# A change to a kernel

A Trainium2 kernel in raw Bass. Each change is traced through the code before it is run; then its result is given, and at the end why.

## The inputs

From the reference program:

~~~python
D_MODEL = 1024
BATCH = 1
SEQ = 1024
DEPTH = 2
DEC_BATCH = 8
DEC_SEQ = 1
PAST_LEN = 4096
PAGE_SIZE = 128
HEAD_DIM = 64
ROT_DIM = HEAD_DIM // 4
ROPE_THETA = 500000.0
DILATED_GROUPS = ((128, 1), (512, 4), (2048, 16))
N_GROUPS_A = len(DILATED_GROUPS)
N_HEADS_A = D_MODEL // HEAD_DIM
N_HEADS_B = D_MODEL // HEAD_DIM
N_KV_HEADS_B = 2
GQA_B = N_HEADS_B // N_KV_HEADS_B
WINDOW_B = 128
BLOCK_B = 128
D_FF = 2816
CONV_W = 3
N_MIXERS = 2
N_LAYERS_A = (DEPTH + 1) // 2
N_LAYERS_B = DEPTH // 2
ALPHA = (2.0 * DEPTH) ** 0.25
BETA = (8.0 * DEPTH) ** -0.25
LN_EPS = 1e-5
NEG_INF = -1e30
SCALE = 1.0 / math.sqrt(HEAD_DIM)
kernel_name = "hybrid_dilated_swa_sink_convffn_step"
~~~

The reference program's inputs, by name, type and shape:

~~~text
x_prompt: float32 [1, 1024, 1024]
x_sample: float32 [8, 1, 1024]
cache_a1: float32 [1, 8, 2, 128, 16, 64]
cache_a2: float32 [1, 8, 2, 512, 16, 64]
cache_a3: float32 [1, 8, 2, 2048, 16, 64]
cache_b: float32 [1, 8, 2, 128, 2, 64]
state_ffn: float32 [2, 8, 2, 2816]
w_qkv_a: float32 [1, 1024, 9216]
w_o_a: float32 [1, 1024, 1024]
w_qkv_b: float32 [1, 1024, 1280]
b_qkv_b: float32 [1, 1280]
sinks_b: float32 [1, 16]
w_o_b: float32 [1, 1024, 1024]
b_o_b: float32 [1, 1024]
w_up: float32 [2, 1024, 5632]
conv_w: float32 [2, 3, 2816]
conv_b: float32 [2, 2816]
w_down: float32 [2, 2816, 1024]
ln_g: float32 [2, 2, 1024]
ln_b: float32 [2, 2, 1024]
~~~

## The kernel

This version passes the check below. Parts that the changes do not touch are left out, as marked.

~~~python
import math
from contextlib import ExitStack
import numpy as np
import concourse.bass as bass
from concourse import mybir
F32 = mybir.dt.float32
F32R = mybir.dt.float32r
ALU = mybir.AluOpType
ACT = mybir.ActivationFunctionType
AX_X = mybir.AxisListType.X
P = 128
D = 1024
SEQ = 1024
NS = 8
T = SEQ + NS
PAST = 4096
HD = 64
# ... lines 18 to 21 left out
NG = len(GROUPS)
DIL = [d for _, d in GROUPS]
NKV_B = 2
GQA_B = NH // NKV_B
DFF = 2816
ALPHA = (2.0 * 2) ** 0.25
LN_EPS = 1e-5
SCALE = 1.0 / math.sqrt(HD)
BIG = 1e30
KT = D // P
PAIRS = NH // 2
QT = SEQ // P
FT = DFF // P
CHUNKS = ((0, 352), (352, 352), (704, T - 704))
NCH = len(CHUNKS)
CW = 352
KEYS = 128
def f32(ap):
    return ap.bitcast(F32)
def need(eng, sem, count):
    if isinstance(count, int) and count <= 0:
        return
    eng.wait_ge(sem, count)
# ... lines 45 to 62 left out
    pe.matmul(out, w_hi, x_hi, start=first, stop=False)
    pe.matmul(out, w_hi, x_lo, start=False, stop=False)
    return pe.matmul(out, w_lo, x_hi, start=False, stop=last)
# ... lines 66 to 87 left out
def pair_tokens(ap, g, s):
    if g == 0:
        return ap[:, 2 * P * s:2 * P * (s + 1)].rearrange("p (i q) -> p i q", i=2)
    if g == 1:
        return class_major(ap, g)[:, s, :].rearrange("p (i q) -> p i q", i=2)
# ... lines 93 to 99 stand in the diff
        def sb(name, shape, dt=F32):
            return ctx.enter_context(nc.sbuf_tensor("a_" + name, shape, dt))
        def ps(name):
            return ctx.enter_context(nc.psum_tensor("a_" + name, [P, 512], F32))
        def sem(name):
            return semaphore(nc, "a_" + name, sems)
# ... lines 106 to 117 left out
        sp = sb("sp", [P, 2, 2, 2, 2 * P])
# ... lines 119 to 134 left out
        with ExitStack() as lent:
# ... lines 136 to 139 left out
            kq_hi[0] = sb_lent("kq_hi0", [P, 2, SEQ])
            kq_lo[0] = sb_lent("kq_lo0", [P, 2, SEQ])
        units_kv = sb("units_kv", [P, 8, KT, P])
        gb = [ps(f"gemm{i}") for i in range(2)]
        s_bank = [ps(f"scores{i}") for i in range(2)]
# ... lines 145 to 151 stand in the diff
        kq_out = [sem("kq_out0"), sem("kq_out1")]
        s_vout, s_vtr, s_vhi, s_vlo = (sem(x) for x in ("vout", "vtr", "vhi", "vlo"))
        s_scores, s_masked, s_probs, s_ptr, s_pthi, s_ptlo, s_pv, s_oev = (
            sem(x) for x in ("scores", "masked", "probs", "ptr", "pthi", "ptlo", "pv", "oev"))
        s_sttr, s_stcp, s_stout, s_srin, s_dve, s_dd, s_mw, s_f, s_fb, s_fbm, s_fbr, s_oout = (
            sem(x) for x in ("sttr", "stcp", "stout", "srin", "dve", "dd", "mw", "f", "fb", "fbm", "fbr", "oout"))
        s_dcon, s_dvs, s_lden, s_ddiag, s_qz, s_gz, s_qbd, s_key, s_val = (
            sem("d_" + x) for x in ("con", "vs", "last_den", "diag", "qz", "gz", "qbd", "key", "val"))
        s_dmin, s_dexp, s_dstep, s_dnorm, s_dtr, s_dpts, s_dn, s_dfin, s_dpn, s_dom, s_dot = (
            sem("d_" + x) for x in ("min", "exp", "step", "norm", "tr", "pts", "dn", "fin", "pn", "om", "ot"))
# ... lines 162 to 175 left out
        ot, ot2 = (turned_sp[:, a:a + 64].rearrange("p (m s) -> p m s", m=PAIRS) for a in (960, 1024))
# ... lines 177 to 210 left out
        def fetch_stats(queue, q, arrived, *which):
            need(queue, s_stout, q * 16)
            for w in which:
                src = dram["st_scr"][w * 48:(w + 1) * 48, :].rearrange("(g h j) i -> g (h j i)", g=NG, h=2)
                queue.dma_start(sr[:, w, 0, :], src[0].rearrange("(r i) -> r i", i=P)).then_inc(arrived, 16)
                for h in range(2):
                    row = src[1, h * SEQ:(h + 1) * SEQ].rearrange("(c b j i) -> b j c i", c=4, b=2, i=32)
                    for b in range(2):
                        queue.dma_start(
                            sr[8 * h + 4 * b:8 * h + 4 * b + 4, w, 1, :].rearrange("j (c i) -> j c i", c=4),
                            row[b]).then_inc(arrived, 16)
                    row = src[2, h * SEQ:(h + 1) * SEQ].rearrange("(c j i) -> j c i", c=16, i=8)
                    queue.dma_start(sr[8 * h:8 * h + 8, w, 2, :].rearrange("j (c i) -> j c i", c=16),
# ... lines 224 to 230 stand in the diff
        def _(sp_e):
            def load_block(b):
                need(sp_e, s_wlo, b - 1)
# ... lines 234 to 249 stand in the diff
                for dst, src in pieces[2 * u:2 * u + 2]:
                    sp_e.dma_start(dst, src).then_inc(s_roll, 16)
            def load_unit(i):
# ... lines 253 to 264 left out
                else:
                    src = dram[f"cache{g}"][b, 1].rearrange("(k s) f -> k s f", s=DIL[g])[:, 0, :]
# ... lines 267 to 300 left out
            for k in range(len(units) // 2 + RD, len(units)):
                load_unit(k)
# ... lines 303 to 310 stand in the diff
        @block.scalar
        def _(act):
            def split_w(b):
                act.wait_ge(w_in[b % 2], 16 * (b // 2 + 1))
                need(act, s_gemm, 3 * (b - 1))
# ... lines 316 to 322 stand in the diff
                need(act, s_stout, 16 * (q - 1))
# ... lines 324 to 338 left out
            def evacuate_o(u):
# ... lines 340 to 344 left out
                for h in range(2):
                    rows = slice(HD * h, HD * h + HD)
                    src = pv_bank[rows, :].rearrange("p (i x q) -> p i x q", i=2, x=2)[:, :, h, :]
# ... lines 348 to 430 left out
        def _(pool):
# ... lines 432 to 434 left out
            def turn(i1, r):
# ... lines 436 to 445 left out
                pool.tensor_tensor(qp[:, r % 2, 0:width], rot[:, 0:width], qp[:, r % 2, 0:width],
                                   ALU.add).then_inc(s_qp, 1)
# ... lines 448 to 450 left out
                hi = class_tiles(kq_hi[i1 % 2][:, r // 3, :], g1)[:, :, a:b]
                lo = class_tiles(kq_lo[i1 % 2][:, r // 3, :], g1)[:, :, a:b]
                pool.tensor_tensor(lo, class_major(qp[:, r % 2, 0:n], g1), f32(hi), ALU.subtract).then_inc(s_kqlo, 1)
            split_w(0)
# ... lines 455 to 461 stand in the diff
                        turn(i + 1, r)
# ... lines 463 to 485 left out
        def _(dve):
# ... lines 487 to 536 left out
            def mask_scores(u):
# ... lines 538 to 540 left out
                for j in range(2):
                    w0 = first_key(u, j)
                    for h in range(2):
# ... lines 544 to 546 left out
                        dve.tensor_tensor_reduce(out=sp[:, u % 2, j, h, w0:],
                                                 in0=s_bank[h][:, 2 * P * j + w0:2 * P * (j + 1)], in1=mk,
                                                 scale=1.0, scalar=3.0e38, op0=ALU.add, op1=ALU.min,
# ... lines 550 to 652 left out
        def _(pe):
# ... lines 654 to 683 left out
            def weigh_values(u):
# ... lines 685 to 688 left out
                for j in range(2):
                    need(pe, s_ptlo, 2 * u + j + 1)
                    b0 = first_key(u, j) // P
                    for b in range(b0, 2):
                        kt = 2 * s + j - 1 + b
# ... lines 694 to 830 left out
N_STAGES = 2 * NCH
# ... lines 832 to 839 left out
def stage_of(kind, c):
    return c if kind == "o" else NCH + c
def stage_end(stage):
    return KT * (stage + 1) if stage < NCH else NCH * KT + FFN_BLOCKS * (stage - NCH + 1)
NORM = [("mean", 0, 0), ("center", 0, 0), ("square", 0, 0)]
NORM += [x for k in (1, 2, 3) for x in (("center", k, k), ("square", k, k), ("add", k, k + 1))]
# ... lines 846 to 851 stand in the diff
        return end + 2 + (10 if stage == 2 else 0)
    if stage == 0:
        return end + 2 + at
    if what == "affine":
        at += 0.5
    return (26, 50)[stage - 1] + int(2 * at) if stage < NCH else end + 2 + int(2 * at)
def norm_steps(b):
    for stage in range(N_STAGES - 1):
# ... lines 860 to 866 stand in the diff
    slots = trunk_slots()
    with ctx:
        def sb(name, shape, dt=F32):
            return ctx.enter_context(nc.sbuf_tensor(f"t{layer}_" + name, shape, dt))
        def sem(name):
            return semaphore(nc, f"t{layer}_" + name, sems)
        banks = [ctx.enter_context(nc.psum_tensor(f"t{layer}_bank{i}", [P, 512], F32)) for i in range(8)]
        g_bank, u_bank, z_bank, mean_bank, var_bank = banks[0:2], banks[2:4], banks[4:6], banks[6], banks[7]
        h_hi = sb("h_hi", [P, FT, CW], F32R)
        h_lo = sb("h_lo", [P, FT, CW], F32R)
# ... lines 877 to 880 left out
        zt = sb("zt", [P, 3, CW])
        sq = sb("sq", [P, 2, CW])
        sums = sb("sums", [P, CW])
        sums2 = sb("sums2", [P, 2, CW])
        rstd = sb("rstd", [P, CW])
        gbuf = sb("gbuf", [P, 2, CW + 2])
        acc = sb("acc", [P, 3, CW])
        hist = sb("hist", [P, FT, 2])
        gtail = sb("gtail", [P, FT, 2 + NS])
        state = sb("state", [P, FT, 2, NS])
        taps = sb("taps", [P, FT, 4])
        ln = sb("ln", [P, 2, 2, KT])
        bias = sb("bias", [P, KT])
# ... lines 894 to 908 stand in the diff
            return KT * stage_of(kind, c) + m
        def block_of(kind, c, m, j):
            if kind == "o":
                return KT * c + m
            base = NCH * KT + FFN_BLOCKS * c
# ... lines 914 to 922 left out
        def tile_due(b):
            for lag in (0, 2):
                tile = tile_before(b - lag)
                if tile and RES_LAG[stage_of(*tile[:2])] == lag:
# ... lines 927 to 937 stand in the diff
        block = ctx.enter_context(nc.Block())
        @block.sync
        def _(sp):
            def source(kind, m, j):
                if kind == "o":
                    return dram["w_o"][m]
# ... lines 944 to 964 stand in the diff
                load_w(b)
                if b == 3:
# ... lines 967 to 974 stand in the diff
                    need(sp, s_y, KT * (NCH + store_y + 1))
                    sp.dma_start(dram["yT"].rearrange("(m p) t -> p m t", p=P)[:, :, off:off + n],
                                 z[:, (NCH + store_y) % 2, :, 0:n]).then_inc(s_out, 16)
            need(sp, s_save, NCH * FT)
            sp.dma_start(dram["gT"][layer], gtail[:, :, :]).then_inc(s_out, 16)
# ... lines 980 to 986 stand in the diff
        @block.scalar
        def _(act):
            def split(b):
                cols = slice(0, pieces(b) * P)
# ... lines 991 to 999 stand in the diff
                need(act, s_blk, b)
                need(act, s_zx, zi - 2)
                if kind == "o":
                    act.activation(zt[:, zi % 3, 0:n], z_bank[m % 2][:, 0:n], ACT.Identity,
                                   bias=bias[:, m:m + 1]).then_inc(s_ze, 1)
                else:
                    act.copy(zt[:, zi % 3, 0:n], z_bank[m % 2][:, 0:n]).then_inc(s_ze, 1)
            def silu(c, m):
                n = CHUNKS[c][1]
                act.wait_ge(s_conv, unit(c, m) + 1)
                act.activation(acc[:, unit(c, m) % 3, 0:n], acc[:, unit(c, m) % 3, 0:n], ACT.Silu).then_inc(s_silu, 1)
# ... lines 1011 to 1020 left out
            def squares(stage, k):
                n, zz = CHUNKS[stage % NCH][1], z[:, stage % 2]
                act.wait_ge(s_zc, 4 * stage + k + 1)
                if k == 0:
                    need(act, s_red, 4 * stage)
# ... lines 1026 to 1033 stand in the diff
                need(act, s_norm, 4 * stage)
                act.activation(rstd[:, 0:n], var_bank[:, 0:n], ACT.Sqrt, bias=eps[:, 0:1]).then_inc(s_sd, 1)
            def high_x(stage, k):
# ... lines 1037 to 1042 stand in the diff
                    else:
                        act.activation(x_hi[:, m, off:off + n], z[:, stage % 2, m, 0:n], ACT.Identity,
                                       scale=ln[:, part, 0, m:m + 1], bias=ln[:, part, 1, m:m + 1]).then_inc(s_xhi, 1)
            def norm(stage, what, k):
                if what == "square":
                    squares(stage, k)
                if what == "dev":
# ... lines 1050 to 1058 stand in the diff
                kind, c, m, j = slots[b]
                if b + 2 < N_BLOCKS:
                    split(b + 2)
# ... lines 1062 to 1069 stand in the diff
                    gate_rows(b, c, m)
                    if m > 0:
                        silu(c, m - 1)
                if kind == "d" and m == 0 and j == 0:
                    silu(c, FT - 1)
                    high_h(c, FT - 2)
                if kind == "d" and m == 0 and j == 1:
                    high_h(c, FT - 1)
                if b == 8:
                    act.wait_ge(s_const, 48)
# ... lines 1080 to 1086 stand in the diff
            pool.memset(hist[:, :, :], 0.0).then_inc(s_set, 1)
            pool.memset(mean_w[:, :], 1.0 / D).then_inc(s_set, 1)
            pool.memset(eps[:, :], LN_EPS).then_inc(s_set, 1)
            def split(b):
                cols = slice(0, pieces(b) * P)
                pool.wait_ge(s_whi, b + 1)
                pool.tensor_tensor(w_lo[:, b % RING, cols], raw[:, b % RING, cols],
                                   f32(w_hi[:, b % RING, cols]), ALU.subtract).then_inc(s_wlo[0], 1)
            def add_z(kind, c, m):
# ... lines 1096 to 1098 left out
                zi, n, zp = z_index(kind, c, m), CHUNKS[c][1], stage % 2
# ... lines 1100 to 1104 left out
                first = z[:, zp, 0, 0:n] if m == 1 else sums[:, 0:n]
                pool.tensor_tensor(sums[:, 0:n], first, z[:, zp, m, 0:n], ALU.add).then_inc(s_add, 1)
            def low_h(c, m):
                n = CHUNKS[c][1]
                pool.wait_ge(s_hhi, unit(c, m) + 1)
                pool.tensor_tensor(h_lo[:, m, 0:n], acc[:, unit(c, m) % 3, 0:n], f32(h_hi[:, m, 0:n]),
# ... lines 1111 to 1116 stand in the diff
                        pool.tensor_scalar(z[:, zp, m, 0:n], z[:, zp, m, 0:n], ln[:, part, 0, m:m + 1],
                                           ln[:, part, 1, m:m + 1], ALU.mult, ALU.add).then_inc(s_y, 1)
            split(0)
            for b in range(N_BLOCKS):
# ... lines 1121 to 1144 left out
                if kind == "d" and m == 0 and j == 1:
                    low_h(c, FT - 1)
                if b == 8:
                    pool.wait_ge(s_const, 48)
# ... lines 1149 to 1155 stand in the diff
            def split(b):
                cols = slice(0, pieces(b) * P)
# ... lines 1158 to 1166 stand in the diff
                stage = stage_of(kind, c)
                dst = z[:, stage % 2, m, 0:n]
                if m % 2 == 0 and stage >= 2:
                    if stored(stage - 2):
                        dve.wait_ge(s_out, 16 * (stage - 2 - NCH + 1))
                    else:
                        dve.wait_ge(s_ln, 4 * (stage - 2) + m // 2 + 1)
                dve.wait_ge(s_ze, zi + 1)
                dve.scalar_tensor_tensor(out=dst, in0=f32(x_hi[:, m, off:off + n]), scalar=ALPHA,
                                         in1=zt[:, zi % 3, 0:n], op0=ALU.mult, op1=ALU.add).then_inc(s_zx, 1)
# ... lines 1177 to 1201 left out
            def gate(b, c, m):
# ... lines 1203 to 1205 left out
                dve.tensor_tensor(a[:, 0:n], a[:, 0:n], u_bank[m % 2][:, 0:n], ALU.mult).then_inc(s_mul, 1)
            def center(stage, k):
                n = CHUNKS[stage % NCH][1]
                zz = two(z[:, stage % 2], k, n)
                dve.wait_ge(s_mean, stage + 1)
                dve.tensor_tensor(zz, zz, mean_bank[:, 0:n].unsqueeze(1).broadcast_to((P, 2, n)),
                                  ALU.subtract).then_inc(s_zc, 1)
            def add_squares(stage, k):
# ... lines 1214 to 1220 stand in the diff
                dve.tensor_tensor(sums2[:, 0, 0:n], sums2[:, 0, 0:n], sums2[:, 1, 0:n], ALU.add).then_inc(s_red, 1)
            def inverse(stage):
                n = CHUNKS[stage % NCH][1]
                dve.wait_ge(s_sd, stage + 1)
                dve.reciprocal(rstd[:, 0:n], rstd[:, 0:n]).then_inc(s_rstd, 1)
            def scale(stage, k):
                n = CHUNKS[stage % NCH][1]
                zz = two(z[:, stage % 2], k, n)
                dve.wait_ge(s_rstd, stage + 1)
                dve.tensor_tensor(zz, zz, rstd[:, 0:n].unsqueeze(1).broadcast_to((P, 2, n)),
                                  ALU.mult).then_inc(s_norm, 1)
# ... lines 1232 to 1236 left out
            def norm(stage, what, k):
# ... lines 1238 to 1249 left out
            def sample_rows():
                taps_of = lambda i: taps[:, :, i].unsqueeze(2).broadcast_to((P, FT, NS))
                old, new = state[:, :, 0, :], state[:, :, 1, :]
                dve.wait_ge(s_const, 48)
                dve.tensor_tensor(old, old, taps_of(0), ALU.mult).then_inc(s_cv, 1)
                dve.wait_ge(s_cv, 1)
                dve.tensor_tensor(old, old, taps_of(3), ALU.add)
                dve.tensor_tensor(new, new, taps_of(1), ALU.mult).then_inc(s_cv, 1)
# ... lines 1258 to 1273 stand in the diff
                        gate(b - 1, c, m - 1)
                if kind == "d" and m == 0 and j == 0:
                    gate(b, c, FT - 1)
                if b == 8:
                    sample_rows()
                for stage, what, k in norm_steps(b):
                    norm(stage, what, k)
# ... lines 1281 to 1287 stand in the diff
            def operands(b):
# ... lines 1289 to 1296 stand in the diff
                    if m == 0:
                        pe.wait_ge(s_ln, 4 * (c + 1))
                    need(pe, s_gev, unit(c, m) - 1)
                    return g_bank[m % 2], x_hi[:, :, off:off + n], x_lo[:, :, off:off + n]
# ... lines 1301 to 1304 left out
                if m == 0:
                    pe.wait_ge(s_hlo, FT * c + k0 + nk)
                if j == 0:
                    need(pe, s_ze, z_index(kind, c, m) - 1)
                return z_bank[m % 2], h_hi[:, k0:k0 + nk, 0:n], h_lo[:, k0:k0 + nk, 0:n]
            def multiply(b):
                kind, c, m, j = slots[b]
                n, nk, wp = CHUNKS[c][1], pieces(b), b % RING
                first, last_block = kind != "d" or j == 0, kind != "d" or j == 2
# ... lines 1314 to 1319 stand in the diff
                last.then_inc(s_blk, 1)
            def norm(stage, what):
                n = CHUNKS[stage % NCH][1]
                if what == "mean":
# ... lines 1324 to 1327 left out
                    pe.matmul(mean_bank[:, 0:n], mean_w[:, :], sums[:, 0:n], start=True, stop=True).then_inc(s_mean, 1)
                if what == "var":
                    pe.wait_ge(s_red, 4 * (stage + 1))
                    need(pe, s_sd, stage)
                    pe.matmul(var_bank[:, 0:n], mean_w[:, :], sums2[:, 0, 0:n], start=True, stop=True).then_inc(s_var, 1)
            for b in range(N_BLOCKS):
# ... lines 1334 to 1342 stand in the diff
        def sb(name, shape, dt=F32):
# ... lines 1344 to 1346 left out
        def sem(name):
            return semaphore(nc, "b_" + name, sems)
# ... lines 1349 to 1367 left out
        sp = sb("sp", [P, 3, 2, 2, 2 * P])
# ... lines 1369 to 1391 left out
        ot = sb("d_ot", [P, PAIRS, NS])
# ... lines 1393 to 1406 left out
        s_const, s_prep = sem("const"), sem("prep")
# ... lines 1408 to 1415 left out
        o_out = [sem("o_out0"), sem("o_out1")]
# ... lines 1417 to 1445 left out
        def _(sp_e):
# ... lines 1447 to 1449 left out
            def store(r):
                off, width = CHUNKS[r % 3]
                need(sp_e, s_qp, r + 1)
                if r < 6:
                    rows = slice(HD * (r // 3), HD * (r // 3) + HD)
                    sp_e.dma_start(dram["kT_b"][rows, off:off + width], qp[0:HD, r % 2, 0:width]
# ... lines 1456 to 1462 stand in the diff
                sp_e.dma_start(dst[:, :], dram[name]).then_inc(s_const, 16)
            sp_e.dma_start(nsink[:, :], dram["sinks"].partition_broadcast(P)).then_inc(s_const, 16)
# ... lines 1465 to 1495 left out
                    store_o(n - 1)
# ... lines 1497 to 1507 stand in the diff
                act.wait_ge(w_in[b % 2], 16 * (b // 2 + 1))
                need(act, s_gemm, 3 * (b - 1))
                act.copy(w_hi[:, b % 2], raw[:, b % 2]).then_inc(s_whi, 1)
            def evacuate(c):
# ... lines 1512 to 1520 left out
                act.activation(ev[:, r % 2, 0:width], gb[c % 2][:, 0:width], ACT.Identity, bias=bias[:, b:b + 1],
                               scale=1.0 if b < 2 else -SCALE).then_inc(s_evac, 1)
            def high(r):
# ... lines 1524 to 1605 left out
        def _(pool):
# ... lines 1607 to 1617 left out
            def low(r):
# ... lines 1619 to 1622 left out
                hi, lo = (k_hi[:, r // 3], k_lo[:, r // 3]) if r < 6 else (q_hi[:, r // 3 % 2], q_lo[:, r // 3 % 2])
# ... lines 1624 to 1631 left out
            for u in range(2):
                need(pool, s_vev, u + 1)
                for kv in range(NKV_B):
                    src = vraw[:, :, kv, :].unsqueeze(2).broadcast_to((P, 4, 2, HD))
                    hi, lo = v_hi[:, kv, 4 * u:4 * u + 4], v_lo[:, kv, 4 * u:4 * u + 4]
# ... lines 1637 to 1649 left out
        def _(dve):
            swap = [i ^ (ROT // 2) if i < ROT else i for i in range(32)]
            def split(b):
                need(dve, s_whi, b + 1)
                dve.tensor_tensor(w_lo[:, b % 2], raw[:, b % 2], f32(w_hi[:, b % 2]), ALU.subtract).then_inc(s_wlo, 1)
# ... lines 1655 to 1678 left out
            def invert(s):
# ... lines 1680 to 1685 left out
                for i in range(2):
                    w0 = first_key(s, i)
                    for h in range(2):
                        dve.tensor_scalar(sp[:, s % 3, i, h, w0:], sp[:, s % 3, i, h, w0:],
                                          rden[:, s % 3, i, h:h + 1], None, ALU.mult).then_inc(s_normed, 1)
            def low_probs(s):
                for i in range(2):
                    c0 = 2 * first_key(s, i)
# ... lines 1694 to 1703 stand in the diff
                    if b < 2:
                        rotate(3 * b + ch)
            split(4)
# ... lines 1707 to 1752 left out
            def finish_samples():
                dve.wait_ge(s_dfin, 1)
                src = gemm_bank[:, PAIRS * NS:2 * PAIRS * NS].rearrange("p (m s) -> p m s", s=NS)
# ... lines 1756 to 1777 left out
        def _(pe):
# ... lines 1779 to 1789 left out
            def part(n, j):
# ... lines 1791 to 1826 left out
            def weigh_values(s):
# ... lines 1828 to 1833 left out
                for i in range(2):
                    need(pe, s_ptlo, 2 * s + i + 1)
                    b0 = first_key(s, i) // P
                    for b in range(b0, 2):
                        kt = 2 * j + i - 1 + b
# ... lines 1839 to 1911 left out
def roll_pieces(dram, it):
    pieces = []
    for g, rows in ((2, 8), (1, 1), (0, 1), (3, 1)):
        src, dst = (dram["cache_b"], dram["roll_b"]) if g == 3 else (dram[f"cache{g}"], dram[f"roll{g}"])
# ... lines 1916 to 1929 left out
def build(nc, dram):
# ... lines 1931 to 1942 stand in the diff
            sp.wait_ge(s_roll, 16 * ROLLS)
def shape_constants():
    f = np.float32
    pos = np.concatenate([np.arange(SEQ), np.full(NS, PAST)]).astype(f)
# ... lines 1947 to 1950 left out
    half = ROT // 2
# ... lines 1952 to 2002 left out
    for layer, w_o in enumerate((w_o_a[0], w_o_b[0])):
# ... lines 2004 to 2012 left out
    ins["ln"] = np.stack([feature_tiles(np.stack([ln_g[i], ln_b[i]], 1)).transpose(0, 2, 3, 1) for i in range(2)])
# ... lines 2014 to 2019 left out
def kernel(**inputs):
# ... lines 2021 to 2024 left out
    dram = {k: nc.dram_tensor(k, v.shape, F32, kind="ExternalInput").ap() for k, v in ins.items()}
    dram.update({k: nc.dram_tensor(k, s, F32, kind="ExternalOutput").ap() for k, s in OUTPUTS.items()})
    dram.update({k: nc.dram_tensor(k, s, F32, kind="Internal").ap() for k, s in SCRATCH.items()})
# ... lines 2028 to 2045 left out
~~~

## The check

Each version is built for the chip and then run in the instruction-level simulator with its race detector on. The run must end, and the outputs must be finite and agree with the reference within bounds. A version can fail by a data race, a semaphore race, a deadlock, NaN or inf, wrong values, a read of memory that it has not written, or a refusal by the build. The simulator fills memory that was never written with NaN and refuses most reads of bytes that still belong to an earlier tile.

## Change 1, to the kernel above

~~~diff
--- before.py
+++ after.py
@@ -93,7 +93,7 @@
     return class_major(ap, g)[:, 4 * s:4 * s + 4, :].rearrange("p (i c) q -> p i c q", i=2)
 def pair_shape(ap, g):
     return ap.rearrange("p i (c q) -> p i c q", c=2) if g == 2 else ap
-def mixer_a(nc, x_hi, x_lo, dram, s_roll):
+def mixer_a(nc, x_hi, x_lo, dram, s_roll, s_oready):
     ctx = ExitStack()
     sems = []
     with ctx:
@@ -145,7 +145,8 @@
         pt_bank = [ps(f"probsT{i}") for i in range(2)]
         pv_bank = ps("pv")
         x_bank = ps("vT_factors")
-        s_const, s_xin, s_xhi, s_xlo, s_sel = (sem(x) for x in ("const", "xin", "xhi", "xlo", "selr"))
+        s_const, s_xhi, s_xlo, s_sel = (sem(x) for x in ("const", "xhi", "xlo", "selr"))
+        x_in = [sem(f"x_in{i}") for i in range(KT)]
         w_in = [sem("w_in0"), sem("w_in1")]
         s_whi, s_wlo, s_gemm, s_evac = (sem(x) for x in ("whi", "wlo", "gemm", "evac"))
         s_shuf, s_t1, s_t2, s_qp, s_kqhi, s_kqlo = (sem(x) for x in ("shuf", "t1", "t2", "qp", "kqhi", "kqlo"))
@@ -224,7 +225,8 @@
                                    row).then_inc(arrived, 16)
         def store_merged(queue, p):
             need(queue, s_fbr, 8 * (p + 1))
-            queue.dma_start(dram["o_scr"][p * P:(p + 1) * P, 0:SEQ], o[:, p % 2, 0, 0:SEQ]).then_inc(s_oout, 16)
+            queue.dma_start(dram["o_scr"][p * P:(p + 1) * P, 0:SEQ], o[:, p % 2, 0, 0:SEQ]
+                            ).then_inc(s_oout if p < PAIRS - 2 else s_oready, 16)
         ctx.callback(clear, nc, sems)
         block = ctx.enter_context(nc.Block())
         @block.sync
@@ -234,16 +236,14 @@
                 sp_e.dma_start(raw[:, b % 2], dram["w_a"][b].rearrange("p (k c) -> p k c", k=KT)).then_inc(w_in[b % 2], 16)
             load_block(0)
             for i in range(6):
-                sp_e.dma_start(o[:, i // NG, i % NG, :], dram["xT"][i * P:(i + 1) * P, :]).then_inc(s_xin, 16)
-                sp_e.wait_ge(s_xin, 16 * (i + 1)) if i == 5 else None
+                sp_e.dma_start(o[:, i // NG, i % NG, :], dram["xT"][i * P:(i + 1) * P, :]).then_inc(x_in[i], 16)
             load_block(1)
+            for i in range(6, KT):
+                sp_e.wait_ge(s_xlo, i - 5)
+                sp_e.dma_start(o[:, 0, i - 6, :], dram["xT"][i * P:(i + 1) * P, :]).then_inc(x_in[i], 16)
             for dst, name in ((cos, "cos"), (sin, "sin"), (mask, "mask_a"), (mask3, "mask_c"), (ident, "ident")):
                 sp_e.dma_start(dst[:, :], dram[name]).then_inc(s_const, 16)
             sp_e.dma_start(vt[0:16, 0:QT * P], dram["sel"]).then_inc(s_const, 16)
-            for i in range(6, KT):
-                sp_e.wait_ge(s_xlo, i - 5)
-                sp_e.dma_start(o[:, 0, i - 6, :], dram["xT"][i * P:(i + 1) * P, :]).then_inc(s_xin, 16)
-                sp_e.wait_ge(s_xin, 16 * (i + 1))
             load_block(2)
             pieces = [piece for it in range(4) for piece in roll_pieces(dram, it)]
             def roll(u):
@@ -303,8 +303,8 @@
             for layer in range(2):
                 sp_e.dma_start(dram["roll_ffn"][layer], dram["ffn_rows"][layer, :, 1, :]).then_inc(s_roll, 16)
             sp_e.wait_ge(s_dot, 1)
-            sp_e.dma_start(dram["o_scr"].rearrange("(m p) s -> p m s", p=P)[:, :, SEQ:T], ot).then_inc(s_oout, 16)
-            sp_e.wait_ge(s_oout, 16 * (PAIRS + 1))
+            sp_e.dma_start(dram["o_scr"].rearrange("(m p) s -> p m s", p=P)[:, :, SEQ:T], ot).then_inc(s_oready, 16)
+            sp_e.wait_ge(s_oout, 16 * (PAIRS - 2))
             sp_e.wait_ge(s_vout, 16 * NI)
             sp_e.wait_ge(kq_out[0], 32 * NI)
             sp_e.wait_ge(kq_out[1], 16 * NI)
@@ -316,7 +316,7 @@
                 act.copy(w_hi[:, b % 2], raw[:, b % 2]).then_inc(s_whi, 1)
             split_w(0)
             for i in range(KT):
-                act.wait_ge(s_xin, 96 if i < 6 else 16 * (i + 1))
+                act.wait_ge(x_in[i], 16)
                 act.copy(x_hi[:, i, :], o[:, (i % 6) // NG, i % NG, :]).then_inc(s_xhi, 1)
             def copy_stats(q):
                 need(act, s_sttr, q)
@@ -455,7 +455,7 @@
             def body(u, i, s):
                 if s in SPLIT_AT and 3 * (i + 1) + SPLIT_AT[s] < NB:
                     split_w(3 * (i + 1) + SPLIT_AT[s])
-                if i == -1 and s == 1:
+                if i == -1 and s == 0:
                     pool.wait_ge(s_const, 16 * 6)
                 if projects(i):
                     for r in TURNED_AT[s]:
@@ -846,6 +846,8 @@
 NORM += [("fold", 0, 5), ("var", 0, 6), ("dev", 0, 6), ("inverse", 0, 6)]
 NORM += [x for k in range(4) for x in (("scale", k, 7 + k), ("high", k, 7 + k), ("affine", k, 8 + k), ("low", k, 9 + k))]
 NORM.sort(key=lambda x: x[2])
+LAST = [("mean", 0)] + [(x, k) for x in ("center", "square") for k in range(4)] + [("add", k) for k in (1, 2, 3)]
+LAST += [("fold", 0), ("var", 0), ("dev", 0), ("inverse", 0)] + [(x, k) for x in ("scale", "high", "affine", "low") for k in range(4)]
 def norm_block(stage, what, at):
     end = stage_end(stage)
     if what == "mean":
@@ -860,7 +862,7 @@
         for what, k, at in NORM:
             if norm_block(stage, what, at) == b:
                 yield stage, what, k
-def trunk(nc, x_hi, x_lo, dram, layer):
+def trunk(nc, x_hi, x_lo, s_oready, dram, layer):
     ctx = ExitStack()
     sems = []
     final = layer == 1
@@ -894,15 +896,15 @@
         mean_w = sb("mean_w", [P, P])
         eps = sb("eps", [P, 1])
         s_const, s_bias, s_ohi, s_olo, s_set = (sem(x) for x in ("const", "bias", "ohi", "olo", "set"))
-        o_in = [sem("o_in0"), sem("o_in1")]
+        o_in = [sem(f"o_in{i}") for i in range(4)]
         w_in = [sem(f"w_in{i}") for i in range(RING)]
         s_whi, s_blk = sem("whi"), sem("blk")
         s_wlo = [sem("wlo_pool"), sem("wlo_dve")]
         s_ze, s_zx, s_z, s_add = (sem(x) for x in ("ze", "zx", "z", "add"))
         s_gev, s_hist, s_save, s_cv, s_conv, s_silu, s_mul, s_hhi, s_hlo = (
             sem(x) for x in ("gev", "hist", "save", "cv", "conv", "silu", "mul", "hhi", "hlo"))
-        s_mean, s_zc, s_sq, s_red, s_var, s_sd, s_rstd, s_norm, s_xhi, s_y, s_ln, s_out = (
-            sem(x) for x in ("mean", "zc", "sq", "red", "var", "sd", "rstd", "norm", "xhi", "y", "lnd", "out"))
+        s_mean, s_zc, s_sq, s_red, s_var, s_sd, s_rstd, s_norm, s_xhi, s_y, s_yodd, s_ln, s_out = (
+            sem(x) for x in ("mean", "zc", "sq", "red", "var", "sd", "rstd", "norm", "xhi", "y", "yodd", "lnd", "out"))
         def unit(c, m):
             return FT * c + m
         def z_index(kind, c, m):
@@ -927,11 +929,14 @@
                     yield tile
         def stored(stage):
             return final and stage >= NCH
-        def o_part(c, half):
+        def o_part(c, q):
             n = CHUNKS[c][1]
-            stage = (h_hi, h_lo)[half]
-            a = 8 * (c % 2) + 4 * half
-            return f32(stage[:, 16:20, 0:n]), h_hi[:, a:a + 4, 0:n], h_lo[:, a:a + 4, 0:n]
+            stage = (h_hi, h_lo)[q // 2][:, 16 + 2 * (q % 2):18 + 2 * (q % 2), 0:n]
+            a = 8 * (c % 2) + 2 * q
+            return f32(stage), h_hi[:, a:a + 2, 0:n], h_lo[:, a:a + 2, 0:n]
+        def squared(stage, k, n):
+            buf = (acc, zt)[k - 2] if stage == N_STAGES - 1 and k > 1 else sq
+            return buf[:, 0:2, 0:n]
         def two(ap, k, n):
             return ap[:, 2 * k:2 * k + 2, 0:n]
         ctx.callback(clear, nc, sems)
@@ -944,21 +949,22 @@
                 if kind in "gu":
                     return dram["w_up"][2 * m + j]
                 return dram["w_down"][3 * m + j]
-            def load_o(c, half):
+            def load_o(c, q):
                 off, n = CHUNKS[c]
-                need(sp, s_olo, 2 * (c - 1) + half + 1)
-                sp.dma_start(o_part(c, half)[0],
-                             dram["o_scr"].rearrange("(m p) t -> p m t", p=P)[:, 4 * half:4 * half + 4, off:off + n]
-                             ).then_inc(o_in[half], 16)
+                need(sp, s_olo, 4 * (c - 1) + q + 1)
+                sp.dma_start(o_part(c, q)[0],
+                             dram["o_scr"].rearrange("(m p) t -> p m t", p=P)[:, 2 * q:2 * q + 2, off:off + n]
+                             ).then_inc(o_in[q], 16)
             def load_w(b):
                 kind, c, m, j = slots[b]
                 n = pieces(b) * P
                 if b >= RING:
                     need(sp, s_wlo[b % 2 if RING % 2 == 0 else 1 - b % 2], (b - RING) // 2 + 1)
                 sp.dma_start(raw[:, b % RING, 0:n], source(kind, m, j)[:, 0:n]).then_inc(w_in[b % RING], 16)
-            load_o(0, 0)
             load_w(0)
-            load_o(0, 1)
+            sp.wait_ge(s_oready, 48 * (layer + 1))
+            for q in range(4):
+                load_o(0, q)
             sp.dma_start(bias[:, :], dram["bias_o"][layer]).then_inc(s_bias, 16)
             for b in range(1, N_BLOCKS):
                 kind, c, m, j = slots[b]
@@ -967,8 +973,8 @@
                     for dst, name in ((state[:, :, :, :], "state"), (taps[:, :, :], "taps"), (ln[:, :, :, :], "ln")):
                         sp.dma_start(dst, dram[name][layer]).then_inc(s_const, 16)
                 if kind == "o" and m == 5 and c + 1 < NCH:
-                    load_o(c + 1, 0)
-                    load_o(c + 1, 1)
+                    for q in range(4):
+                        load_o(c + 1, q)
                 if stored(stage_of("d", c - 1)) and kind == "g" and m == 14:
                     store_y = c - 1
                     off, n = CHUNKS[store_y]
@@ -980,7 +986,8 @@
             if final:
                 off, n = CHUNKS[NCH - 1]
                 for k in range(KT // 2):
-                    need(sp, s_y, KT * (N_STAGES - 1) + 2 * k + 2)
+                    need(sp, s_y, KT * (N_STAGES - 1) + k + 1)
+                    need(sp, s_yodd, k + 1)
                     sp.dma_start(two(dram["yT"].rearrange("(m p) t -> p m t", p=P)[:, :, off:off + n], k, n),
                                  two(z[:, (N_STAGES - 1) % 2], k, n)).then_inc(s_out, 16)
             need(sp, s_out, 16 * (1 + NCH - 1 + KT // 2 if final else 1))
@@ -991,9 +998,9 @@
                 act.wait_ge(w_in[b % RING], 16 * (b // RING + 1))
                 need(act, s_blk, b - RING + 1)
                 act.copy(w_hi[:, b % RING, cols], raw[:, b % RING, cols]).then_inc(s_whi, 1)
-            def split_o(c, half):
-                src, hi, _ = o_part(c, half)
-                act.wait_ge(o_in[half], 16 * (c + 1))
+            def split_o(c, q):
+                src, hi, _ = o_part(c, q)
+                act.wait_ge(o_in[q], 16 * (c + 1))
                 act.copy(hi, src).then_inc(s_ohi, 1)
             def evacuate_z(b, kind, c, m):
                 zi, n = z_index(kind, c, m), CHUNKS[c][1]
@@ -1026,8 +1033,10 @@
                     need(act, s_var, stage)
                     act.activation(sums2[:, :, 0:n], two(zz, k, n), ACT.Square).then_inc(s_sq, 1)
                 else:
-                    need(act, s_red, 4 * stage + k - 1)
-                    act.activation(sq[:, :, 0:n], two(zz, k, n), ACT.Square).then_inc(s_sq, 1)
+                    if stage == N_STAGES - 1 and k == 2:
+                        act.wait_ge(s_hlo, NCH * FT)
+                    need(act, s_red, 4 * stage + (0 if stage == N_STAGES - 1 else k - 1))
+                    act.activation(squared(stage, k, n), two(zz, k, n), ACT.Square).then_inc(s_sq, 1)
             def deviation(stage):
                 n = CHUNKS[stage % NCH][1]
                 act.wait_ge(s_var, stage + 1)
@@ -1037,6 +1046,8 @@
                 (off, n), part = CHUNKS[stage % NCH], stage // NCH
                 act.wait_ge(s_norm, 4 * stage + k + 1)
                 for m in (2 * k, 2 * k + 1):
+                    if stored(stage) and stage == N_STAGES - 1 and m % 2:
+                        continue
                     if stored(stage):
                         act.activation(z[:, stage % 2, m, 0:n], z[:, stage % 2, m, 0:n], ACT.Identity,
                                        scale=ln[:, part, 0, m:m + 1], bias=ln[:, part, 1, m:m + 1]).then_inc(s_y, 1)
@@ -1050,9 +1061,9 @@
                     deviation(stage)
                 if what == "high":
                     high_x(stage, k)
-            split_o(0, 0)
             split(0)
-            split_o(0, 1)
+            for q in range(4):
+                split_o(0, q)
             split(1)
             act.wait_ge(s_bias, 16)
             for b in range(N_BLOCKS):
@@ -1062,8 +1073,8 @@
                 if tile_before(b):
                     evacuate_z(b, *tile_before(b))
                 if kind == "o" and m == 6 and c + 1 < NCH:
-                    split_o(c + 1, 0)
-                    split_o(c + 1, 1)
+                    for q in range(4):
+                        split_o(c + 1, q)
                 if kind == "g" and m > 1:
                     high_h(c, m - 2)
                 if kind == "u":
@@ -1080,7 +1091,7 @@
                 for stage, what, k in norm_steps(b):
                     norm(stage, what, k)
             evacuate_z(N_BLOCKS, "d", NCH - 1, KT - 1)
-            for what, k, at in NORM:
+            for what, k in LAST:
                 norm(N_STAGES - 1, what, k)
         @block.gpsimd
         def _(pool):
@@ -1111,6 +1122,11 @@
                                    ALU.subtract).then_inc(s_hlo, 1)
             def norm(stage, what, k):
                 n, zp, part = CHUNKS[stage % NCH][1], stage % 2, stage // NCH
+                if what == "affine" and stored(stage) and stage == N_STAGES - 1:
+                    m = 2 * k + 1
+                    pool.wait_ge(s_norm, 4 * stage + k + 1)
+                    pool.tensor_scalar(z[:, zp, m, 0:n], z[:, zp, m, 0:n], ln[:, part, 0, m:m + 1],
+                                       ln[:, part, 1, m:m + 1], ALU.mult, ALU.add).then_inc(s_yodd, 1)
                 if what == "affine" and not stored(stage):
                     for m in (2 * k, 2 * k + 1):
                         pool.wait_ge(s_xhi, KT * stage + m + 1)
@@ -1149,7 +1165,7 @@
                 for stage, what, k in norm_steps(b):
                     norm(stage, what, k)
             add_z("d", NCH - 1, KT - 1)
-            for what, k, at in NORM:
+            for what, k in LAST:
                 norm(N_STAGES - 1, what, k)
         @block.vector
         def _(dve):
@@ -1158,9 +1174,9 @@
                 dve.wait_ge(s_whi, b + 1)
                 dve.tensor_tensor(w_lo[:, b % RING, cols], raw[:, b % RING, cols],
                                   f32(w_hi[:, b % RING, cols]), ALU.subtract).then_inc(s_wlo[1], 1)
-            def split_o(c, half):
-                src, hi, lo = o_part(c, half)
-                dve.wait_ge(s_ohi, 2 * c + half + 1)
+            def split_o(c, q):
+                src, hi, lo = o_part(c, q)
+                dve.wait_ge(s_ohi, 4 * c + q + 1)
                 dve.tensor_tensor(lo, src, f32(hi), ALU.subtract).then_inc(s_olo, 1)
             def residual(kind, c, m):
                 zi, (off, n) = z_index(kind, c, m), CHUNKS[c]
@@ -1214,7 +1230,7 @@
                 n = CHUNKS[stage % NCH][1]
                 dve.wait_ge(s_sq, 4 * stage + k + 1)
                 need(dve, s_red, 4 * stage + k - 1)
-                dve.tensor_tensor(sums2[:, :, 0:n], sums2[:, :, 0:n], sq[:, :, 0:n], ALU.add).then_inc(s_red, 1)
+                dve.tensor_tensor(sums2[:, :, 0:n], sums2[:, :, 0:n], squared(stage, k, n), ALU.add).then_inc(s_red, 1)
             def fold_squares(stage):
                 n = CHUNKS[stage % NCH][1]
                 dve.wait_ge(s_red, 4 * stage + 3)
@@ -1258,16 +1274,16 @@
                 dve.wait_ge(s_cv, 2)
                 dve.tensor_tensor(old, old, new, ALU.add).then_inc(s_cv, 1)
                 dve.wait_ge(s_cv, 3)
-            split_o(0, 0)
-            split_o(0, 1)
+            for q in range(4):
+                split_o(0, q)
             split(1)
             for b in range(N_BLOCKS):
                 kind, c, m, j = slots[b]
                 if b % 2 == 1 and b + 2 < N_BLOCKS:
                     split(b + 2)
                 if kind == "o" and m == 6 and c + 1 < NCH:
-                    split_o(c + 1, 0)
-                    split_o(c + 1, 1)
+                    for q in range(4):
+                        split_o(c + 1, q)
                 if kind == "u":
                     convolve(c, m)
                     if m > 0:
@@ -1281,7 +1297,7 @@
                 for tile in tile_due(b):
                     residual(*tile)
             residual("d", NCH - 1, KT - 1)
-            for what, k, at in NORM:
+            for what, k in LAST:
                 norm(N_STAGES - 1, what, k)
         @block.tensor
         def _(pe):
@@ -1289,8 +1305,8 @@
                 kind, c, m, j = slots[b]
                 off, n = CHUNKS[c]
                 if kind == "o":
-                    if m in (0, 4):
-                        pe.wait_ge(s_olo, 2 * c + 2)
+                    if m == 0 and c > 0:
+                        pe.wait_ge(s_olo, 4 * c + 4)
                     need(pe, s_ze, z_index(kind, c, m) - 1)
                     return z_bank[m % 2], h_hi[:, 8 * (c % 2):8 * (c % 2) + 8, 0:n], h_lo[:, 8 * (c % 2):8 * (c % 2) + 8, 0:n]
                 if kind == "g":
@@ -1314,6 +1330,8 @@
                 pe.wait_ge(s_wlo[b % 2], b // 2 + 1)
                 out, xh, xl = operands(b)
                 for kt in range(nk):
+                    if b == 0 and kt % 2 == 0:
+                        pe.wait_ge(s_olo, kt // 2 + 1)
                     cols = slice(kt * P, (kt + 1) * P)
                     last = product(pe, out[:, 0:n], w_hi[:, wp, cols], w_lo[:, wp, cols], xh[:, kt], xl[:, kt],
                                    first and kt == 0, last_block and kt == nk - 1)
@@ -1334,9 +1352,9 @@
                 for stage, what, k in norm_steps(b):
                     norm(stage, what)
                 multiply(b)
-            for what, k, at in NORM:
+            for what, k in LAST:
                 norm(N_STAGES - 1, what)
-def mixer_b(nc, x_hi, x_lo, dram):
+def mixer_b(nc, x_hi, x_lo, dram, s_oready):
     ctx = ExitStack()
     sems = []
     with ctx:
@@ -1456,7 +1474,8 @@
                                    ).then_inc(r_out[r % 2], 16)
             def store_o(n):
                 need(sp_e, s_oev, PER * (n + 1))
-                sp_e.dma_start(dram["o_scr"][n * P:(n + 1) * P, 0:SEQ], o[:, n % 2, :]).then_inc(o_out[n % 2], 16)
+                sp_e.dma_start(dram["o_scr"][n * P:(n + 1) * P, 0:SEQ], o[:, n % 2, :]
+                               ).then_inc(o_out[n % 2] if n < PAIRS - 2 else s_oready, 16)
             load(0)
             load(1)
             for dst, name in ((cos, "cos"), (sin, "sin"), (mask, "mask_b"), (ident, "ident"), (bias, "bias_b")):
@@ -1497,11 +1516,10 @@
             steps(body)
             store_o(PAIRS - 1)
             sp_e.wait_ge(s_dot, 1)
-            sp_e.dma_start(dram["o_scr"].rearrange("(m p) s -> p m s", p=P)[:, :, SEQ:T], ot[:, :, :]).then_inc(s_dot, 16)
+            sp_e.dma_start(dram["o_scr"].rearrange("(m p) s -> p m s", p=P)[:, :, SEQ:T], ot[:, :, :]).then_inc(s_oready, 16)
             for i in range(2):
-                sp_e.wait_ge(o_out[i], 16 * PAIRS // 2)
+                sp_e.wait_ge(o_out[i], 16 * (PAIRS // 2 - 1))
                 sp_e.wait_ge(r_out[i], 16 * 3)
-            sp_e.wait_ge(s_dot, 17)
         @block.scalar
         def _(act):
             def split(b):
@@ -1694,10 +1712,10 @@
                     need(dve, s_pthi, 2 * s + i + 1)
                     dve.tensor_tensor(pt_lo[:, s % 2, i, c0:], pt_bank[i][:, c0:], f32(pt_hi[:, s % 2, i, c0:]),
                                       ALU.subtract).then_inc(s_ptlo, 1)
+            split(0)
             dve.wait_ge(s_const, 16 * 6)
             dve.tensor_scalar(nsink[:, :], nsink[:, :], -1.0, None, ALU.mult)
             dve.tensor_scalar(bias[:, 3:], bias[:, 3:], -SCALE, None, ALU.mult).then_inc(s_prep, 1)
-            split(0)
             for b in range(3):
                 split(b + 1)
                 for ch in range(3):
@@ -1931,12 +1949,13 @@
     x_hi = nc.alloc_sbuf_tensor("x_hi", [P, KT, T], F32R)
     x_lo = nc.alloc_sbuf_tensor("x_lo", [P, KT, T], F32R)
     s_roll = nc.alloc_semaphore("rolled")
-    mixer_a(nc, x_hi, x_lo, dram, s_roll)
+    s_oready = nc.alloc_semaphore("o_ready")
+    mixer_a(nc, x_hi, x_lo, dram, s_roll, s_oready)
     for layer in range(2):
         if layer:
-            mixer_b(nc, x_hi, x_lo, dram)
+            mixer_b(nc, x_hi, x_lo, dram, s_oready)
         names = {"w_o": f"w_o{layer}", "w_up": f"w_up{layer}", "w_down": f"w_down{layer}"}
-        trunk(nc, x_hi, x_lo, {**dram, **{k: dram[v] for k, v in names.items()}}, layer)
+        trunk(nc, x_hi, x_lo, s_oready, {**dram, **{k: dram[v] for k, v in names.items()}}, layer)
     with nc.Block() as block:
         @block.sync
         def _(sp):
~~~

### Trace

1. Hunks in order.
- `mixer_a` takes `s_oready`. `s_xin` becomes `x_in[0..7]`.
- `store_merged` increments `s_oready` for p = 6, 7.
- The sync queue drops two x waits and moves the constants behind x 6 and 7. The `ot` store goes to `s_oready`, and the end wait is `16 * (PAIRS - 2)`.
- Scalar waits on `x_in[i]`. Pool's constant wait moves to s == 0.
- `LAST` is added. `trunk` takes `s_oready`, `o_in` has four members, and `s_yodd` is new.
- `o_part`, `load_o` and `split_o` work in quarters. `squared` borrows `acc` and `zt`.
- The last affine is shared between Scalar and Pool. PE waits per quarter in block 0.
- `mixer_b`: last stores go to `s_oready`, the end waits change, and DVE `split(0)` moves ahead of the constants.
- `build` allocates `s_oready`.

2. x loads. The first six go to `o[:, i // NG, i % NG]`, each with its own semaphore. i=6 waits `s_xlo` 1 and lands on `o[:, 0, 0]`; i=7 waits 2 and lands on `o[:, 0, 1]`. The low half of tile i needs the high half, so both readers are finished. Scalar waits `x_in[i]` at 16, the full count of one DMA. With two DMAs in flight, partial counts cannot mix.

3. Could the moved constants deadlock? Sync now needs `s_xlo` 2 before issuing them. The low-half code and DVE's early constant waits are left out. Pool's printed wait sits in `body`, after the prologue. The count is five names plus `sel`, 96 = 16 * 6. No printed line closes a cycle.

4. `s_oready` counts. Mixer A adds p=6, p=7 and `ot`: 48. The trunk waits `48 * (layer + 1)` = 48. Mixer B adds n=6, 7 and `ot`: 96, and layer 1 waits 96. Each wait needs every increment issued so far, so arrival order is irrelevant. The semaphore comes from `nc.alloc_semaphore` and is absent from `sems`, so `clear` leaves it alone.

5. `s_oout` now gets p=0..5, 96 = 16 * 6. In mixer B, `o_out[0]` gets n=0, 2, 4 and `o_out[1]` gets 1, 3, 5: 48 each, equal to `16 * (8 // 2 - 1)`. Refilling a slot for n=7 needs only the store of n=5, the third on its parity. `s_dot` 17 was only the completion of the `ot` store, now carried by `s_oready`.

6. Can a late store still be reading SBUF when the trunk has begun? Its block no longer waits for p=6, p=7 or `ot`. In the trunk, `load_w(0)` is issued before `sp.wait_ge(s_oready, ...)`. `split(0)` on Scalar and Pool writes `w_hi` and `w_lo` slot 0, and Pool memsets `hist`, `mean_w` and `eps`. None of these waits for `s_oready`. If addresses coincide with mixer A's `o[:, 0..1, 0]` or `ot`, or with mixer B's `o` or `d_ot`, this can be a data race.

7. Addresses, as far as they can be formed. `x_hi` and `x_lo` take 2 * 33,024 = 66,048 bytes, and `h_hi` and `h_lo` take 2 * 30,976 = 61,952. The ring and `z` therefore lie at or above about 128,000, if allocation is in order. Everything in the `h_hi`/`h_lo` span is first written by `load_o` or behind it, and `load_o` is behind the wait. The mixers' `o` declarations and the trunk's `raw`/`w_hi`/`w_lo` lines are left out, so overlap is neither shown nor excluded. The exposed writes are three 4 KiB slots and under 1 KiB of constants. This stays open.

8. Trunk's o quarters. q=0,1 stage in `h_hi` tiles 16:18 and 18:20; q=2,3 in the same tiles of `h_lo`. Results go to tiles `8 * (c % 2) + 2 * q`, at most 14:16, so staging is disjoint. For c=1, q=0 the load waits `s_olo` 1; for c=2, q=3 it waits 8. Those are exactly the last reads of each staging quarter. Scalar waits `o_in[q]` at 16(c+1), and DVE waits `s_ohi` 4c+q+1.

9. PE. Block 0 waits `s_olo` 1, 2, 3, 4 at kt 0, 2, 4, 6. Later chunks wait 4c+4 at m=0, so m=4 needs nothing more. For c=2 the target is again tiles 0:8. Scalar's `split(b + 2)` waits on `s_blk`, so chunk 0's products are finished by then. Startup order: Scalar does `split(0)`, four quarters, then `split(1)`; DVE does four quarters, then `split(1)`. No cycle.

10. `LAST` on the squares. DVE centres k=0..3 (`s_zc` 4s+1..4s+4). Scalar squares 0 into `sums2`, 1 into `sq`, 2 into `acc[0:2]` and 3 into `zt[0:2]`. With s=5, all wait `s_red` 20, meaning stage 4 is folded and `sq` is free. Adds wait `s_sq` 22, 23, 24 and `s_red` 20, 21, 22; fold waits 23. `s_red` ends at 24, which PE's variance needs.

11. Are `acc` and `zt` still being read? `acc` has `act.wait_ge(s_hlo, NCH * FT)` = 66, the last Pool read. The DVE products precede `high_h`. `zt` is read by `residual`; each increments `s_zx`, Pool's adds follow, then `s_mean`, then `s_zc`. Scalar's k=3 square waits `s_zc` 24, so that chain orders it.

12. Last affine, layer 1. Scalar increments `s_y` for m=0, 2, 4, 6: 41 to 44. Sync needs `8 * 5 + k + 1`, the same values. Pool handles m=2k+1 after `s_norm` 20+k+1 and gives `s_yodd` k+1. Both read `ln`, waited for at b == 8. The rows are disjoint, and the operands are fp32 in SBUF, legal on Pool. `s_out` needs 16 * 7 and gets one `gT`, two early and four final stores. Layer 0 keeps both tiles on Pool.

13. Mixer B. DVE's `split(0)` needs only `s_whi` 1. Scalar's prologue is left out; a wait on `s_prep` before its first split would hang, but none is printed. The loop still begins with `split(b + 1)`, so block 0 is split once.

14. Weighing. Counts, values and reused buffers close. The riskiest access is the trunk's early slot-0 traffic against the unwaited stores from the mixers. No wait on `s_oready` orders those two; disjoint addresses would save it. The `o` staging itself is closed by `sp.wait_ge(s_oready, 48 * (layer + 1))`. With no overlap shown, a pass is forecast, and a data race is the main alternative.

Verdict before the run: it passes the check (chance of passing: 62 in 100).

### Result

The version read memory that it had not written, or went out of bounds.

~~~text
RuntimeError: Attempt to read data for sbuf tensor b_d_ot (id: 107) accessed memory that's potentially conflicting with
  - t1_mean_w (line 872, 
~~~

## Trying a fix

Step 6 found this fault: mixer B's unwaited `ot` store still reads `b_d_ot` (id 107) when Pool memsets `t1_mean_w` (line 872 belongs to that tensor; the message is cut there). Pool must wait for `s_oready` 96 first; in layer 0, 48.

~~~diff
--- before.py
+++ after.py
@@ -1096,4 +1096,5 @@
         @block.gpsimd
         def _(pool):
+            pool.wait_ge(s_oready, 48 * (layer + 1))
             pool.memset(hist[:, :, :], 0.0).then_inc(s_set, 1)
             pool.memset(mean_w[:, :], 1.0 / D).then_inc(s_set, 1)
~~~

The wait counts all three late stores, so the memsets and Pool's `split(0)` follow their last reads. No cycle arises, because those stores were issued before the trunk's block. The early weight load stays. The remaining risk is slot 0 of `raw` or `w_hi`, still written early: if either lies on a mixer's `o`, a second fault can show. Those declarations are left out, so a pass is likely but not certain. Chance of passing: 77 in 100.

The patched version passed the check.

The pass confirms that the memset of `mean_w` had to follow the late `ot` store; the patched version was not run on a chip. The patch cures that fault and gives up the overlap of Pool's memsets and its `split(0)` with the late stores. `raw` and `w_hi` slot 0 are still written before any wait on `s_oready`; their declarations are left out, so that this does no harm rests on the run that passed and not on printed addresses. A wait at mixer B's end was another place.

## Why change 1 failed

The bytes of a scoped buffer may be written anew only after the last DMA that reads them has read them, and every engine or DMA that writes them needs that order; the rule comes from the code and the message. Before the change, `sp_e.wait_ge(s_dot, 17)` at the end of mixer B's block supplied it, through the end of that block, for all engines; that a block's end holds back every engine is inferred from the kernel that passed before the change. The Trainium skill's DMA page says that only the full semaphore increment tells that a transfer is done, so on a chip the store could send 1/1024 in place of attention outputs (not run).

The trace in hindsight. Step 5 went wrong first: "`s_dot` 17 was only the completion of the `ot` store, now carried by `s_oready`". That wait had a second duty, holding mixer B's scope open until `ot` had been read, and a wait on the next block's sync queue does not take it over for Pool. Step 7 could not form the addresses, and step 14 turned "neither shown nor excluded" into a pass.

The printed lines already showed tensors entered through `ExitStack`, a trunk that allocates afresh after the mixer, and three Pool memsets ahead of any wait. With no ordering line to quote, the suspicion should have carried the forecast. Its label of data race was also not the form in which the checker reports it: a read of bytes that another tensor now holds.

The other stores that step 6 exposes, p=6, p=7 and `ot` of mixer A and n=6, n=7 of mixer B, appear in no message. In the patched version Pool waits for them too.

To carry over. When a change moves a block's final DMA wait into the next block, check separately the DRAM bytes that the DMA writes and the scoped SBUF bytes that it reads. Every engine or DMA that writes those SBUF bytes anew must be ordered after the read, for example by a wait of its own or through a semaphore that it already waits for.
